# A change to a kernel

A Trainium2 kernel in Tile. Each change is traced through the code before it is run; then its result is given, and at the end why.

## The inputs

From the reference program:

~~~python
D_MODEL = 1024
BATCH = 1
SEQ = 2048
DEPTH = 1
CONV_CH = D_MODEL
CONV_K = 3
GMLP_CH = D_MODEL
GMLP_GROUPS = 8
GMLP_GROUP_CH = GMLP_CH // GMLP_GROUPS
CHUNK = 128
MEM_LEN = 256
XA_HEADS = 4
XA_HEAD_DIM = D_MODEL // XA_HEADS
XA_WIDTH = XA_HEADS * XA_HEAD_DIM
N_BRANCH = 3
W_IN_SIZES = (CONV_CH, CONV_CH, CONV_CH, GMLP_CH, GMLP_CH, XA_WIDTH, N_BRANCH * D_MODEL)
W_IN_COLS = sum(W_IN_SIZES)
W_IN_SPLITS = tuple(int(s) for s in np.cumsum(W_IN_SIZES)[:-1])
N_EXPERTS = 32
TOP_K = 4
D_FF = D_MODEL
SWIGLU_LIMIT = 7.0
SWIGLU_ALPHA = 1.702
LN_EPS = 1e-5
DEEPNORM_ALPHA = (2 * DEPTH) ** 0.25
DEEPNORM_BETA = (8 * DEPTH) ** -0.25
kernel_name = "hybrid_conv_gmlp_xattn_moe_deepnorm"
_first_inputs = setup_inputs
_narrow_inputs = setup_inputs
~~~

The reference program's inputs, by name, type and shape:

~~~text
x: float32 [1, 2048, 1024]
mem: float32 [1, 256, 1024]
w_in: float32 [1, 1024, 9216]
b_gate: float32 [1, 3072]
conv_w: float32 [1, 3, 1024]
gmlp_ws: float32 [1, 8, 128, 128]
gmlp_b: float32 [1, 8, 128]
gmlp_ln_g: float32 [1, 1024]
gmlp_ln_b: float32 [1, 1024]
mem_ln_g: float32 [1, 1024]
mem_ln_b: float32 [1, 1024]
w_kv: float32 [1, 1024, 2048]
w_conv_proj: float32 [1, 1024, 1024]
w_gmlp_proj: float32 [1, 1024, 1024]
w_xa_proj: float32 [1, 1024, 1024]
w_out: float32 [1, 1024, 1024]
ln1_g: float32 [1, 1024]
ln1_b: float32 [1, 1024]
w_router: float32 [1, 1024, 32]
b_router: float32 [1, 32]
w_gate_up: float32 [1, 32, 1024, 2048]
b_gate_up: float32 [1, 32, 2048]
w_down: float32 [1, 32, 1024, 1024]
b_down: float32 [1, 32, 1024]
ln2_g: float32 [1, 1024]
ln2_b: float32 [1, 1024]
~~~

## The kernel

This version passes the check below. Parts that the changes do not touch are left out, as marked.

~~~python
from contextlib import ExitStack
import concourse.bass as bass
import concourse.tile as tile
from concourse import mybir
from concourse.bass import ds
from concourse.masks import make_identity
from concourse._compat import with_exitstack
F32 = mybir.dt.float32
F32R = mybir.dt.float32r
BF16 = mybir.dt.bfloat16
I32 = mybir.dt.int32
U32 = mybir.dt.uint32
# ... lines 13 to 15 left out
PSUM = bass.MemoryType.PSUM
P = 128
D = 1024
KT = D // P
SEQ = 2048
TC = 512
NCHUNK = SEQ // TC
# ... lines 23 to 28 left out
UC = 256
NU = D // UC
# ... lines 31 to 33 left out
DUMMY = P
NROW = SEQ + DUMMY
LW = 32
LU = SEQ // P + 1
LSH = 12
NBLK = SEQ * TOPK // P + NE
CAPS = (552, 532, 476, 460, 416, 372, 344, 332, 324, 308, 304, 300, 288, 284, 272, 260,
        216, 212, 208, 196, 188, 188, 184, 176, 176, 160, 112, 104, 96, 80, 64, 52)
HALF = NE // 2
ORDER = tuple(r for i in range(HALF) for r in (NE - 1 - i, i))
COL_CB, COL_CC, COL_CH, COL_GU, COL_GV, COL_Q, COL_G = (i * D for i in range(7))
class Kern:
    def __init__(self, ctx, tc, a, out, dbg=None):
        self.ctx, self.tc, self.nc, self.a, self.out, self.dbg = ctx, tc, tc.nc, a, out, dbg or {}
        self.items = []
        self.bg = []
        self.scat = None
    def split(self, hi, lo, src):
# ... lines 52 to 58 stand in the diff
            self.nc.sync.dma_start(raw, src.rearrange("(k p) c -> p k c", p=P))
        return raw
    def half_unit(self):
        i, self.nhalf = self.nhalf, (self.nhalf + 1) % self.whalves
        wp, tag, bufs = (self.wp, "", 3) if i < 3 else (self.wp2, "2", self.whalves - 3)
        hi = wp.tile([P, KT // 2, UC], F32R, tag="whi" + tag, name="whi", bufs=bufs)
        lo = wp.tile([P, KT // 2, UC], F32R, tag="wlo" + tag, name="wlo", bufs=bufs)
        return hi, lo
    def split_half(self, raw, q):
        hi, lo = self.half_unit()
        self.split(hi, lo, raw[:, q * 4 : q * 4 + 4, :])
        return hi, lo
    def item(self, src, pe, epi=None, split=None):
        self.items.append((src, pe, epi, split or self.split_half))
    def run_items(self):
        items, self.items = self.items, []
        n = len(items)
        raws, parts = {}, {}
        wi = [i for i in range(n) if items[i][0] is not None]
        nl = ns = 0
        def load(upto):
            nonlocal nl
            while nl < min(upto, len(wi)):
                raws[wi[nl]] = self.load_unit(items[wi[nl]][0])
                nl += 1
# ... lines 84 to 102 stand in the diff
                self.bg.pop(0)()
            if items[i][2] is not None:
                items[i][2](ps)
    def mm_ch(self, parts, xh, xl, n, name="mm"):
        ps = self.pp.tile([P, 2, 512], F32, tag="mm", name=name)
        te = self.nc.tensor
        for q in range(2):
            hi, lo = parts[q]
            for ct in range(2):
                cs = slice(ct * P, ct * P + P)
                for k in range(4):
# ... lines 114 to 117 left out
                    te.matmul(o, hi[:, k, cs], xh[:, kk, :], start=first, stop=False)
                    te.matmul(o, hi[:, k, cs], xl[:, kk, :], start=False, stop=False)
                    te.matmul(o, lo[:, k, cs], xh[:, kk, :], start=False, stop=last)
        return ps
    def mm_tok(self, parts, xh, xl, name="mt"):
        ps = self.pp.tile([P, TT, UC], F32, tag="mm", name=name)
        te = self.nc.tensor
        for q in range(2):
            hi, lo = parts[q]
            for t in range(TT):
                tsl = slice(t * P, t * P + P)
# ... lines 129 to 137 left out
    def rstd(self, pool, v, n, name):
        ve = self.nc.vector
        hv = pool.tile([P, n], F32, tag=f"hv{n}", name="hv_" + name, bufs=2)
        ve.tensor_scalar(hv, v, EPS, None, ALU.add)
# ... lines 142 to 144 left out
        ve.tensor_scalar(y.bitcast(I32), s.bitcast(I32), -1.0, float(0x5F3759DF), ALU.mult, ALU.add)
        ve.tensor_scalar(hv, hv, -0.5, None, ALU.mult)
        for _ in range(3):
            ve.tensor_tensor(s, y, y, ALU.mult)
            ve.tensor_tensor(s, s, hv, ALU.mult)
            ve.scalar_tensor_tensor(y, s, 1.5, y, ALU.add, ALU.mult)
        return y
    def ln_stats(self, pool, x, mv, name):
        ve = self.nc.vector
# ... lines 154 to 157 left out
    def ln_affine(self, x, mean, rs, g, b):
        ve = self.nc.vector
        ve.scalar_tensor_tensor(x, x, mean, g, ALU.subtract, ALU.mult)
        ve.scalar_tensor_tensor(x, x, rs, b, ALU.mult, ALU.add)
# ... lines 162 to 165 left out
        self.bgate = cp.tile([P, 3 * KT], F32, name="bgate")
        self.convw = cp.tile([P, 3, KT], F32, name="convw")
        self.gam = cp.tile([P, KT], F32, name="gam")
        self.bet = cp.tile([P, KT], F32, name="bet")
        for j in range(3):
            nc.gpsimd.dma_start(self.convw[:, j, :], a["conv_w"][0, j].rearrange("(k p) -> p k", p=P), allow_slow_non_contiguous=True)
        nc.gpsimd.dma_start(self.bgate, a["b_gate"][0].rearrange("(k p) -> p k", p=P), allow_slow_non_contiguous=True)
        nc.gpsimd.dma_start(self.gam, a["gmlp_ln_g"][0].rearrange("(k p) -> p k", p=P), allow_slow_non_contiguous=True)
        nc.gpsimd.dma_start(self.bet, a["gmlp_ln_b"][0].rearrange("(k p) -> p k", p=P), allow_slow_non_contiguous=True)
# ... lines 175 to 181 stand in the diff
        self.ident = self.cp.tile([P, P], F32, name="ident")
# ... lines 183 to 188 stand in the diff
            self.pp = c2.enter_context(tc.tile_pool(name="pp", bufs=3, space=PSUM))
            self.pt = c2.enter_context(tc.tile_pool(name="pt", bufs=2, space=PSUM))
            self.wst = pa.tile([P, 2, KT, P], F32R, name="wst")
            self.b2 = pa.tile([P, KT, P], F32, name="b2")
            self.halo = pa.tile([P, KT, 2], F32, name="halo")
            self.bst = pa.tile([3 * NE, D], F32R, name="bst")
            self.gtt = pa.tile([3 * NE, TC], F32R, name="gtt")
            self.wr = pa.tile([P, KT, 2, NE], F32R, name="wr")
            self.brt = pa.tile([P, NE], F32, name="brt")
# ... lines 198 to 207 left out
            while self.bg:
                self.bg.pop(0)()
        with ExitStack() as c3:
            self.moe(c3)
# ... lines 212 to 217 left out
    def tr_psum(self, name):
        return self.pt.tile([P, 512], F32, tag="tr", name=name)
    def load_x(self, c):
        self.xm = self.pa.tile([P, TT, D], F32, tag="big", name="xm")
        for t in range(TT):
            row = c * TC + t * P
            self.nc.gpsimd.dma_start(self.xm[:, t, :], self.a["x"][0, row : row + P, :])
    def x_transpose(self, k):
        pt = self.tr_psum("xT")
        for t in range(TT):
            self.nc.tensor.transpose(pt[:, t * P : t * P + P], self.xm[:, t, k * P : k * P + P], self.ident)
        self.split(self.xh[:, k, :], self.xl[:, k, :], pt)
    def setup_tasks(self):
        nc, a, pa = self.nc, self.a, self.pa
        te, ve, se, gp = nc.tensor, nc.vector, nc.scalar, nc.gpsimd
        S = {}
        def load_mem():
            S["m"] = pa.tile([P, TT, D], F32, tag="Bh", name="mr")
            gp.dma_start(S["m"][:, 0:2, :], a["mem"][0].rearrange("(t p) d -> p t d", p=P))
# ... lines 237 to 244 left out
        def mem_tr():
            mt = pa.tile([P, 2, KT, MEM], F32R, tag="M", name="memT")
            self.mth, self.mtl = mt[:, 0], mt[:, 1]
            for k in range(0, KT, 2):
                pt = self.tr_psum("mT")
                for j in range(2):
                    for t in range(2):
                        te.transpose(pt[:, j * MEM + t * P : j * MEM + t * P + P], S["m"][:, t, (k + j) * P : (k + j) * P + P], self.ident)
                self.split(self.mth[:, k : k + 2, :], self.mtl[:, k : k + 2, :], pt.rearrange("p (j m) -> p j m", j=2))
# ... lines 254 to 256 left out
        def load_ws():
            S["w"] = pa.tile([P, KT, P], F32, tag="t4", name="wsr", bufs=2)
            gp.dma_start(S["w"], a["gmlp_ws"][0].rearrange("g t s -> t g s"))
            gp.affine_select(S["w"], S["w"], [[0, KT], [-1, P]], ALU.is_ge, 0.0, base=0, channel_multiplier=1)
            wrt = S["wr"] = pa.tile([P, KT, NE], F32, tag="u", name="wrt", bufs=1)
            gp.dma_start(wrt, a["w_router"][0].rearrange("(k p) e -> p k e", p=P))
            self.bcast_row(self.brt, a["b_router"][0])
        def ws_tr():
            self.split(self.wr[:, :, 0, :], self.wr[:, :, 1, :], S["wr"])
            S["f"] = pa.tile([P, KT, P], F32, tag="t4", name="wsf", bufs=2)
            for g in range(0, KT, 4):
                pt = self.tr_psum("wsT")
                for j in range(4):
                    te.transpose(pt[:, j * P : j * P + P], S["w"][:, g + j, :], self.ident)
                se.activation(S["f"][:, g : g + 4, :], pt.rearrange("p (g t) -> p g t", g=4), AF.Copy)
            self.split(self.wst[:, 0], self.wst[:, 1], S["f"])
            S["gb"] = pa.tile([P, KT, P], F32, tag="acc", name="gb")
            gp.dma_start(S["gb"], a["gmlp_b"][0].rearrange("g t -> (g t)").partition_broadcast(P))
        def ws_sum():
            ones = pa.tile([P, P], F32, tag="u", name="ones", bufs=1)
            ve.memset(ones, 1.0)
            for g in range(0, KT, 4):
                pr = self.tr_psum("rs")
                te.matmul(pr, ones, S["f"][:, g : g + 4, :].rearrange("p g t -> p (g t)"), start=True, stop=True)
                for j in range(4):
                    ve.scalar_tensor_tensor(self.b2[:, g + j, :], pr[:, j * P : j * P + P], self.bet[:, g + j : g + j + 1], S["gb"][:, g + j, :], ALU.mult, ALU.add)
        def load_bias():
            bd = S["bd"] = pa.tile([3 * NE, D], F32, tag="t4", name="bd", bufs=2)
            for i in range(3):
                gp.dma_start(bd[i * NE : i * NE + NE, :], a["b_down"][0])
        def bias():
            bd = S["bd"]
            se.activation(self.bst, bd, AF.Copy)
            mid = slice(NE, 2 * NE)
            bl = pa.tile([3 * NE, D], F32, tag="t4", name="bl", bufs=2)
# ... lines 292 to 294 left out
    def setup_items(self):
        nc, a, pa = self.nc, self.a, self.pa
        te, se = nc.tensor, nc.scalar
# ... lines 298 to 302 left out
        for which in range(2):
            for j in range(NU):
                c0 = which * D + j * UC
                self.item(a["w_kv"][0][:, c0 : c0 + UC], lambda w: self.mm_ch(w, self.mth, self.mtl, MEM), kv_epi(which, j))
        wq = {}
        def q_tr(h):
            def pe(raws):
                raw = raws[0]
                t = wq[h] = pa.tile([P, 2, 2, D], F32R, tag=("big", "M")[h % 2], name="wqT")
                for d in range(2):
                    for c4 in range(2):
                        pt = self.tr_psum("wqT")
                        for j in range(4):
                            te.transpose(pt[:, j * P : j * P + P], raw[:, c4 * 4 + j, d * P : d * P + P], self.ident)
                        cs = slice(c4 * 512, c4 * 512 + 512)
                        self.split(t[:, 0, d, cs], t[:, 1, d, cs], pt)
# ... lines 319 to 321 left out
        def q_mm(h):
            t = wq.pop(h)
            for c4 in range(2):
                stage = pa.tile([P, 4, HD], F32, tag="t4", name="mstage", bufs=2)
                for c2 in range(2):
                    ps = self.pp.tile([P, 2, 512], F32, tag="mm", name="mq")
                    for j in range(2):
                        c = c4 * 4 + c2 * 2 + j
                        o = ps[:, j, :HD]
                        cs = slice(c * P, c * P + P)
                        for d in range(2):
                            kk = 2 * h + d
                            te.matmul(o, t[:, 0, d, cs], self.kth[:, kk, :], start=d == 0, stop=False)
                            te.matmul(o, t[:, 0, d, cs], self.ktl[:, kk, :], start=False, stop=False)
                            te.matmul(o, t[:, 1, d, cs], self.kth[:, kk, :], start=False, stop=d == 1)
                    se.activation(stage[:, c2 * 2 : c2 * 2 + 2, :], ps[:, :, :HD], AF.Copy, scale=HD ** -0.5)
                nc.gpsimd.dma_start(self.md[c4 * 512 : c4 * 512 + 512, h * HD : h * HD + HD].rearrange("(k p) c -> p k c", p=P), stage)
        for h in range(HEADS):
            self.item(a["w_in"][0][:, COL_Q + h * HD : COL_Q + h * HD + HD], q_tr(h), None, split=lambda raw, q: raw)
        def v_pe(j):
            def pe(parts):
                for h2 in range(2):
                    stage = pa.tile([P, 4, UC], F32, tag="t4", name="vstage", bufs=2)
                    hi, lo = parts[h2]
                    for hh in range(2):
                        h = 2 * h2 + hh
                        ps = self.pp.tile([P, 2, 512], F32, tag="mm", name="mvv")
                        for mt in range(2):
                            o = ps[:, mt, :UC]
                            ms = slice(mt * P, mt * P + P)
# ... lines 352 to 357 left out
                        se.activation(stage[:, 2 * hh : 2 * hh + 2, :], ps[:, :, :UC], AF.Copy)
                    nc.gpsimd.dma_start(self.vd[h2 * 512 : h2 * 512 + 512, j * UC : j * UC + UC].rearrange("(k p) c -> p k c", p=P), stage)
# ... lines 360 to 362 left out
        for j in range(NU):
            self.item(a["w_xa_proj"][0][:, j * UC : j * UC + UC], v_pe(j))
    def routing_init(self):
        nc, tc, cp = self.nc, self.tc, self.cp
        gp, ve = nc.gpsimd, nc.vector
        self.lists = tc.dram_tile([NE * P * LW, 2], I32, name="lists")
        pa = self.pa
        lt = pa.tile([P, NE // 2, LU, 2], I32, tag="t4", name="lt", bufs=2)
        gp.memset(lt, 0.0)
        gp.iota(lt[:, :, :, 0], [[0, NE // 2], [0, LU]], base=SEQ, channel_multiplier=1)
        lv = self.lists.rearrange("(e p t) w -> p e (t w)", e=NE, p=P)
        for h in range(2):
            gp.dma_start(lv[:, h * NE // 2 : (h + 1) * NE // 2, : 2 * LU], lt.rearrange("p e t w -> p e (t w)"))
# ... lines 376 to 382 stand in the diff
        self.ones_b = cp.tile([P, P], BF16, name="ones_b")
        ve.memset(self.ones_b, 1.0)
        gp.affine_select(self.lower, self.ones_b, [[1, P]], ALU.is_gt, 0.0, base=0, channel_multiplier=-1)
        self.pad = cp.tile([P, 1], F32, name="pad")
        self.cum = cp.tile([P, NE], F32, name="cum")
        ve.memset(self.cum, 0.0)
    def router(self, t, th, tl):
        nc = self.nc
        te, ve = nc.tensor, nc.vector
# ... lines 392 to 401 left out
        ve.tensor_tensor(lg, ps[:, :NE], self.brt, ALU.add)
        ve.tensor_tensor(lg, ps[:, NE : 2 * NE], lg, ALU.add)
# ... lines 404 to 406 left out
        ve = self.nc.vector
# ... lines 408 to 411 left out
    def route_tasks(self, c, ts):
        nc, sm = self.nc, self.sm
        te, ve, se, gp = nc.tensor, nc.vector, nc.scalar, nc.gpsimd
        n, t0 = len(ts), ts[0]
        sl = slice(t0, t0 + n)
        S = {}
        def choose():
            gt = S["gt"] = sm.tile([P, n, TOPK], F32, tag="gt", name="gt")
            ve.tensor_tensor(gt, self.v8[:, sl, :TOPK], self.v8[:, sl, 0:1].to_broadcast([P, n, TOPK]), ALU.subtract)
            se.activation(gt, gt, AF.Exp)
# ... lines 422 to 431 left out
            ve.tensor_reduce(sel, eq.rearrange("p t k e -> p t e k"), AX.X, ALU.add)
            ve.tensor_copy(selb, sel.rearrange("p t e -> p (t e)"))
            for t in range(n):
                ve.tensor_copy(cumb[:, t * NE : t * NE + NE], self.cum)
                ve.tensor_tensor(self.cum, self.cum, sel[:, t, :], ALU.add)
        def place():
            eq, gt = S["eq"], S["gt"]
            ps = self.tr_psum("pos")
# ... lines 440 to 447 left out
            ve.tensor_reduce(pf, pq, AX.X, ALU.add)
# ... lines 449 to 455 left out
            ve.tensor_reduce(sg, gt, AX.X, ALU.add)
# ... lines 457 to 459 left out
            gp.iota(ent[:, :, :, 0], [[P, n], [0, TOPK]], base=c * TC + t0 * P, channel_multiplier=1)
            for t in range(n):
                for k in range(TOPK):
                    gp.memset(self.pad, 0.0)
                    i = gp.indirect_dma_start(
                        out=self.lists[:], out_offset=bass.IndirectOffsetOnAxis(ap=dst[:, t, k : k + 1], axis=0),
                        in_=ent[:, t, k, :], in_offset=None)
                    if self.scat is not None:
# ... lines 468 to 475 left out
            ve.tensor_reduce(g, pq.rearrange("p t k e -> p t e k"), AX.X, ALU.add)
            se.activation(gs[:, :, 0, :].bitcast(F32R), g, AF.Copy)
            ve.tensor_copy(gs[:, :, 1, :], gs[:, :, 0, :])
            ve.tensor_tensor(gs[:, :, 2, :], g, gs[:, :, 0, :], ALU.subtract)
        def spread():
            gs = S["gs"]
            pt = self.tr_psum("gT")
            for t in range(n):
                te.transpose(pt[: 3 * NE, t * P : t * P + P], gs[:, t].rearrange("p h e -> p (h e)"), self.ident)
            se.activation(self.gtt[:, t0 * P : (t0 + n) * P], pt[: 3 * NE, : n * P], AF.Copy)
        return [choose, place, spread]
    def yacc_init(self, c, t, r):
        nc = self.nc
        for q in range(2):
            ps = self.tr_psum("gb")
            nc.tensor.matmul(ps, self.gtt[:, t * P : t * P + P], self.bst[:, q * 512 : q * 512 + 512], start=True, stop=True)
# ... lines 492 to 498 stand in the diff
        cp = self.cp
        cb = sm.tile([P, NE], BF16, tag="cb", name="cb")
        ve.tensor_copy(cb, self.cum)
        ps = self.tr_psum("cnt")
        te.matmul(ps[:, :NE], self.ones_b, cb, start=True, stop=True)
        cnt = cp.tile([P, NE], F32, name="cnt")
        ve.tensor_copy(cnt, ps[:, :NE])
        key = cp.tile([P, NE], F32, name="key")
        ve.tensor_scalar(key, cnt, float(NE), None, ALU.mult)
# ... lines 508 to 511 left out
        ve.tensor_reduce(col[:, 0:1], tmp, AX.X, ALU.add)
        ve.tensor_tensor(tmp, cnt[:NE, :], self.ident[:NE, :NE], ALU.mult)
        ve.tensor_reduce(col[:, 1:2], tmp, AX.X, ALU.add)
        ve.tensor_scalar(tmp, key[:NE, :], col[:, 0:1], None, ALU.is_gt)
        ve.tensor_reduce(col[:, 2:3], tmp, AX.X, ALU.add)
        onehot = cp.tile([NE, NE], F32, name="onehot")
        ve.tensor_scalar(onehot, self.iota_e[:NE, :], col[:, 2:3], None, ALU.is_equal)
        lhs = cp.tile([NE, NE], F32, name="rlhs")
        ve.memset(lhs, 0.0)
        gp.iota(lhs[:, 0:1], [[0, 1]], base=0, channel_multiplier=1, allow_small_or_imprecise_dtypes=True)
        self.iota_c = lhs[:, 0:1]
        pe = self.tr_psum("eid")
        te.matmul(pe[:NE, :NE], lhs, onehot, start=True, stop=True)
        self.eid = cp.tile([1, NE], I32, name="eid")
# ... lines 526 to 540 stand in the diff
            if i == 0:
                e.fetch()
                for t in range(e.T):
# ... lines 544 to 560 stand in the diff
        caps = cp.tile([NE, NE], F32, name="caps")
        for r in range(NE):
            gp.memset(caps[:, r : r + 1], float(CAPS[r]))
        v = cp.tile([NE, 8], F32, name="ov")
        vi = cp.tile([NE, 2], I32, name="ovi")
        vb = cp.tile([NE, 2], BF16, name="ovb")
        cap, over, base, top, off = (v[:, i : i + 1] for i in range(5))
        ve.tensor_tensor(caps, caps, self.onehot, ALU.mult)
        ve.tensor_reduce(cap, caps, AX.X, ALU.add)
        ve.tensor_tensor(over, self.rcol[:, 1:2], cap, ALU.subtract)
        ve.tensor_scalar(over, over, 0.0, float(P - 1), ALU.max, ALU.add)
# ... lines 572 to 579 left out
        ve.tensor_tensor(top, base, over, ALU.add)
        ve.tensor_scalar(off, base, float(-P), None, ALU.mult)
        ve.tensor_tensor(off, off, cap, ALU.add)
        blk = cp.tile([NE, NBLK], F32, name="blk")
        gp.iota(blk, [[1, NBLK]], base=0, channel_multiplier=0, allow_small_or_imprecise_dtypes=True)
# ... lines 585 to 588 left out
        ve.tensor_scalar(mk[:, 1, :], blk, float(P), off, ALU.mult, ALU.add)
# ... lines 590 to 593 left out
        pt = self.tr_psum("ovt")
        te.matmul(pt[:, : 3 * NBLK], ones, mk.rearrange("e a b -> e (a b)"), start=True, stop=True)
        self.tabs = cp.tile([P, NBLK], F32, name="tabs")
        self.tabe = cp.tile([P, NBLK], I32, name="tabe")
        ve.tensor_copy(self.tabs, pt[:, NBLK : 2 * NBLK])
        ve.tensor_copy(self.tabe, pt[:, 2 * NBLK : 3 * NBLK])
        tot = cp.tile([1, 2], F32, name="tot")
        toti = cp.tile([1, 1], I32, name="toti")
        ve.tensor_reduce(tot[:, 0:1], pt[0:1, :NBLK], AX.X, ALU.add)
        ve.tensor_copy(toti, tot[:, 0:1])
        self.iota_p = cp.tile([P, 1], F32, name="iota_p")
# ... lines 605 to 632 stand in the diff
                e.gate_epi(ps, j)
            elif kind == "u":
                e.up_epi(ps, j)
            else:
                e.down_epi(ps, j)
        self.item((e, kind, j), pe, epi)
    def final(self, c4):
        nc, a = self.nc, self.a
        ve, se, gp = nc.vector, nc.scalar, nc.gpsimd
        pf = c4.enter_context(self.tc.tile_pool(name="pf", bufs=1))
        g = pf.tile([P, D], F32, name="ln2g")
        b = pf.tile([P, D], F32, name="ln2b")
        self.bcast_row(g, a["ln2_g"][0])
        self.bcast_row(b, a["ln2_b"][0])
# ... lines 647 to 653 stand in the diff
            rs = self.rstd(pf, mv[:, :, 1], G, "2")
            nm = pf.tile([P, G], F32, tag="nm", name="nm", bufs=2)
            ve.scalar_tensor_tensor(nm, mv[:, :, 0], -1.0, rs, ALU.mult, ALU.mult)
            for t in range(G):
                se.activation(y[:, t, :], y[:, t, :], AF.Identity, bias=nm[:, t : t + 1], scale=rs[:, t : t + 1])
                ve.tensor_tensor(y[:, t, :], y[:, t, :], g, ALU.mult)
                gp.tensor_tensor(y[:, t, :], y[:, t, :], b, ALU.add)
                row = (t0 + t) * P
                nc.scalar.dma_start(self.out[0, row : row + P, :], y[:, t, :])
class Chunk:
    def __init__(self, k, c):
        self.k, self.c = k, c
    def wcol(self, base, j):
        return self.k.a["w_in"][0][:, base + j * UC : base + j * UC + UC]
# ... lines 668 to 671 left out
    def emit(self, nxt):
        k, c = self.k, self.c
        a = k.a
        last = nxt is None
        if c == 0:
            early, late = k.setup_tasks()
            k.bg += early
# ... lines 679 to 681 left out
        for j in range(1, NU):
            for w in ("cc", "ch", "cb"):
                self.conv_item(w, j)
        if c == 0:
            k.item(None, lambda w: k.bg.extend(late))
            k.setup_items()
        for j in range(NU):
            k.item(self.wcol(COL_GV, j), self.zt, self.gv_epi(j))
        self.projections(0, a["w_conv_proj"][0], "y", range(NU))
        for j in range(NU):
# ... lines 692 to 694 left out
        self.projections(1, a["w_gmlp_proj"][0], "gm", range(NU))
        self.projections(2, k.vd, "pr", range(NU - 2))
        self.gate_item(2, NU - 2)
        self.gate_item(2, NU - 1)
        if not last:
            self.proj_item(2, k.vd, "pr", NU - 2, lambda: nxt.transposes(range(0, KT // 2)))
            self.proj_item(2, k.vd, "pr", NU - 1, lambda: nxt.transposes(range(KT // 2, KT)))
            nxt.conv_item("cc", 0)
            nxt.conv_item("ch", 0)
            for j in range(NU):
                k.item(a["w_out"][0][:, j * UC : j * UC + UC], lambda w: k.mm_tok(w, *self.mg), self.out_epi(j))
        else:
            self.wo = [None] * NU
            self.proj_item(2, k.vd, "pr", NU - 2)
            self.wo_item(0)
            self.wo_item(1)
            self.proj_item(2, k.vd, "pr", NU - 1)
# ... lines 712 to 723 left out
    def ch_epi(self, j):
        k, pa, ve, se = self.k, self.k.pa, self.k.nc.vector, self.k.nc.scalar
        def epi(ps):
            self.acc = pa.tile([P, 2, TC], F32, tag="acc", name="acc")
            for ct in range(2):
# ... lines 729 to 734 left out
                se.activation(acc, u[:, 2:], AF.Copy, scale=k.convw[:, 2, kk : kk + 1])
                ve.scalar_tensor_tensor(acc, u[:, 1 : TC + 1], k.convw[:, 1, kk : kk + 1], acc, ALU.mult, ALU.add)
                ve.scalar_tensor_tensor(acc, u[:, 0:TC], k.convw[:, 0, kk : kk + 1], acc, ALU.mult, ALU.add)
        return epi
    def cb_epi(self, j):
        k, ve = self.k, self.k.nc.vector
# ... lines 741 to 749 left out
    def gv_epi(self, j):
        k = self.k
        def epi(ps):
            if j == 0:
                self.gv = k.pa.tile([P, TT, D], F32, tag="big", name="gv")
            k.nc.scalar.activation(self.gv[:, :, j * UC : j * UC + UC], ps, AF.Gelu_apprx_tanh)
            if j == NU - 1:
                k.bg += [lambda t=t: self.gv_ln(t) for t in range(TT)]
        return epi
    def gv_ln(self, t):
        k, ve = self.k, self.k.nc.vector
# ... lines 761 to 768 left out
    def gate_item(self, b, j):
        self.k.item(self.wcol(COL_G + b * D, j), self.zx, self.gate_epi(b, j))
    def proj_item(self, b, w, src, j, extra=None):
# ... lines 772 to 777 left out
        k.item(w[:, j * UC : j * UC + UC], pe, self.proj_epi(b, j))
# ... lines 779 to 795 left out
    def proj_epi(self, b, j):
        k, ve = self.k, self.k.nc.vector
        def epi(ps):
# ... lines 799 to 803 left out
            for ct in range(2):
# ... lines 805 to 809 left out
                else:
                    ve.tensor_tensor(g, ps[:, ct, :], g, ALU.mult)
                    ve.tensor_tensor(m, m, g, ALU.add)
                if b == 2:
                    k.split(self.mg[0][:, kk, :], self.mg[1][:, kk, :], m)
            if b == 2 and j == NU - 1:
                self.r = k.pa.tile([P, TT, D], F32, tag="M", name="r")
                k.nc.gpsimd.dma_start(self.r, k.a["x"][0, self.c * TC : self.c * TC + TC].rearrange("(t p) d -> p t d", p=P))
                self.lw = k.pa.tile([P, 2, D], F32, tag="big", name="lw")
# ... lines 819 to 821 left out
    def gu_pe(self, j):
        k, te = self.k, self.k.nc.tensor
        def pe(w):
            ps = self.zx(w)
            fs = []
            for ct in range(2):
                g = 2 * j + ct
                f = k.tr_psum("f")
                gs = slice((g % 4) * P, (g % 4) * P + P)
# ... lines 831 to 836 left out
                fs.append(f)
            return ps, fs
        return pe
    def gu_epi(self, j):
        k, ve, se = self.k, self.k.nc.vector, self.k.nc.scalar
        def epi(r):
# ... lines 843 to 846 left out
            se.activation(gs, ps, AF.Gelu_apprx_tanh)
            for ct in range(2):
                kk = 2 * j + ct
                t = k.pa.tile([P, TT, P], F32, tag="u", name="ft", bufs=1)
                ve.scalar_tensor_tensor(
                    t, fs[ct].rearrange("p (n t) -> p n t", n=TT), k.gam[:, kk : kk + 1],
                    k.b2[:, kk : kk + 1, :].to_broadcast([P, TT, P]), ALU.mult, ALU.add)
# ... lines 854 to 857 left out
    def sc_epi(self, h):
        k, ve, se = self.k, self.k.nc.vector, self.k.nc.scalar
        def epi(ps):
            if h == 0:
                self.p = k.pa.tile([P, TT, D], F32, tag="big", name="probs")
# ... lines 863 to 865 left out
            for t in range(TT):
                se.activation(self.p[:, t, h * HD : h * HD + HD], ps[:, t, :], AF.Exp, bias=nm[:, t : t + 1], accum_out=sm[:, t : t + 1])
# ... lines 868 to 871 left out
            k.bg.append(lambda: self.p_tr(h))
        return epi
    def p_tr(self, h):
# ... lines 875 to 877 left out
        for mt in range(2):
            kk = 2 * h + mt
            pt = k.tr_psum("pT")
            for t in range(TT):
                k.nc.tensor.transpose(pt[:, t * P : t * P + P], self.p[:, t, kk * P : kk * P + P], k.ident)
            k.split(self.pr[0][:, kk, :], self.pr[1][:, kk, :], pt)
# ... lines 884 to 889 left out
    def out_epi(self, j):
        k, ve = self.k, self.k.nc.vector
        def epi(ps):
            r = self.r[:, :, j * UC : j * UC + UC]
            ve.scalar_tensor_tensor(r, r, ALPHA, ps, ALU.mult, ALU.add)
            if j == NU - 1:
# ... lines 896 to 900 left out
                for t in range(TT + 1):
                    k.bg.append(lambda t=t: norm(t))
                    if t < TT:
                        k.bg.append(lambda t=t: self.x1_tr(t))
                k.bg += k.route_tasks(self.c, range(TT))
                for h in range(2):
                    k.bg.append(lambda h=h: [k.yacc_init(self.c, t, self.r) for t in (2 * h, 2 * h + 1)])
        return epi
    def wo_item(self, j):
        k = self.k
        def split(raw, q):
# ... lines 912 to 918 left out
            else:
                self.x1s = k.slot("B")
                hi, lo = (p[:, : KT // 2, UC:] for p in self.x1s)
            k.split(hi, lo, raw[:, q * 4 : q * 4 + 4, :])
            self.wo[j] = self.wo[j] or []
            self.wo[j].append((hi, lo))
            return hi, lo
        k.item(k.a["w_out"][0][:, j * UC : j * UC + UC], lambda w: None, None, split=split)
    def last_pe(self, t):
        k, te = self.k, self.k.nc.tensor
        def pe(_):
            ps = k.pp.tile([P, NU, UC], F32, tag="mm", name="lo")
            xh, xl = self.mg
            tsl = slice(t * P, t * P + P)
            for q in range(2):
                for j in range(NU):
# ... lines 935 to 950 left out
    def last_epi(self, t):
        k, ve = self.k, self.k.nc.vector
        def epi(ps):
            r = self.r[:, t, :]
            ve.scalar_tensor_tensor(r, r, ALPHA, ps.rearrange("p j c -> p (j c)"), ALU.mult, ALU.add)
# ... lines 956 to 971 left out
    def ln1(self, t):
# ... lines 973 to 978 left out
        row = self.c * TC + t * P
        k.nc.gpsimd.dma_start(k.x1d[row : row + P, :], x)
    def x1_tr(self, t):
# ... lines 982 to 984 left out
            if not last:
                self.x1s = k.slot("B")
            self.x1t = {}
        x = self.r[:, t, :]
        i = t % 2 if last else t
        h, l = self.x1t[t] = tuple(p[:, :, i * P : i * P + P] for p in self.x1s)
        for kk in range(0, KT, 4):
            pt = k.tr_psum("x1T")
            for j in range(4):
# ... lines 994 to 1000 stand in the diff
        self.T = -(-C // P)
        self.m = C - (self.T - 1) * P
        self.half = self.m <= P // 2
        self.F = (self.T - 1) * P if self.half else C
        self.mw = self.m if self.T == 1 else max(self.m, 97)
        self.FW = self.F if self.half else (self.T - 1) * P + self.mw
        self.two = C < 256
# ... lines 1008 to 1013 stand in the diff
        self.biases()
        self.lst = k.sm.tile([P, SEQ // P, 2], I32, tag="lst", name="lst", bufs=3)
        src = k.lists.rearrange("(e p t) w -> e p (t w)", e=NE, p=P)[ds(self.reg, 1), :, : 2 * (LU - 1)]
        nc.sync.dma_start(self.lst.rearrange("p t w -> p (t w)"), src.rearrange("a p x -> (a p) x"))
    def biases(self):
# ... lines 1019 to 1025 stand in the diff
        k, nc = self.k, self.k.nc
        ve = nc.vector
        self.reg = nc.sync.value_load(k.tabe[0:1, ds(i, 1)], min_val=0, max_val=NE - 1)
        self.biases()
        dst = k.sm.tile([P, 1], I32, tag="odst", name="odst")
        pi = k.sm.tile([P, 1], I32, tag="opi", name="opi")
        ph = k.sm.tile([P, 1], I32, tag="oph", name="oph")
        st = k.sm.tile([P, 1], F32, tag="ost", name="ost")
        ve.tensor_copy(st, k.tabs[:, ds(i, 1)])
        ve.tensor_copy(dst, k.tabe[:, ds(i, 1)])
        ve.tensor_tensor(st, st, k.iota_p, ALU.add)
# ... lines 1037 to 1039 left out
        self.lst = k.sm.tile([P, 1, 2], I32, tag="olst", name="olst")
        nc.gpsimd.indirect_dma_start(
            out=self.lst[:, 0, :], out_offset=None, in_=k.lists[:],
            in_offset=bass.IndirectOffsetOnAxis(ap=dst[:], axis=0))
    def src(self, kind, j):
        a = self.k.a
        if kind == "d":
            w = a["w_down"][0][ds(self.reg, 1), :, j * UC : j * UC + UC]
        else:
            c0 = (kind == "u") * D + j * UC
            w = a["w_gate_up"][0][ds(self.reg, 1), :, c0 : c0 + UC]
# ... lines 1051 to 1053 left out
    def gather(self, t):
        k, nc = self.k, self.k.nc
        m = self.rows(t)
        xg = self.xg[t] = k.px.tile([P, D], F32, tag="xg", name="xg", bufs=2)
        nc.gpsimd.indirect_dma_start(
            out=xg[:m, :], out_offset=None, in_=k.x1d[:],
            in_offset=bass.IndirectOffsetOnAxis(ap=self.lst[:m, t, 0:1], axis=0))
    def prep(self, t):
        k, nc = self.k, self.k.nc
        m = self.rows(t)
        xg = self.xg.pop(t)
        for h in range(0, KT, 4):
            pt = k.tr_psum("xsT").rearrange("p (j t) -> p j t", j=4)
            for j in range(4):
                nc.tensor.transpose(pt[:, j, :m], xg[:m, (h + j) * P : (h + j) * P + P], k.ident[:m, :m])
            cs = slice(t * P, t * P + m)
            k.split(self.xs[:, h : h + 4, 0, cs], self.xs[:, h : h + 4, 1, cs], pt[:, :, :m])
    def up(self, parts, kind, j):
        k, te = self.k, self.k.nc.tensor
        C, xs = self.C, self.xs
        pss = [k.pp.tile([P, 2, 512], F32, tag="mm", name="up") for _ in self.sub]
        for q in range(2):
            hi, lo = parts[q]
            for (s0, s1), ps in zip(self.sub, pss):
                for ct in range(2):
                    cs = slice(ct * P, ct * P + P)
                    for kk in range(4):
                        kg = q * 4 + kk
                        first, last = kg == 0, kg == KT - 1
                        if self.two:
                            o = ps[:, ct, : 2 * C]
                            xv = xs[:, kg, :, :].rearrange("p h c -> p (h c)")
                            te.matmul(o, hi[:, kk, cs], xv, start=first, stop=False)
                            te.matmul(ps[:, ct, :C], lo[:, kk, cs], xs[:, kg, 0, :], start=False, stop=last)
                        else:
                            o = ps[:, ct, : s1 - s0]
                            te.matmul(o, hi[:, kk, cs], xs[:, kg, 0, s0:s1], start=first, stop=False)
                            te.matmul(o, hi[:, kk, cs], xs[:, kg, 1, s0:s1], start=False, stop=False)
                            te.matmul(o, lo[:, kk, cs], xs[:, kg, 0, s0:s1], start=False, stop=last)
        return pss
    def biased(self, t, ps, ct, b, hi_lim, lo_lim, n):
        ve, se = self.k.nc.vector, self.k.nc.scalar
        C = self.C
        if self.two:
            se.activation(t, ps[:, ct, C : 2 * C], AF.Identity, bias=b)
            ve.tensor_tensor(t, ps[:, ct, :C], t, ALU.add)
            if lo_lim is None:
# ... lines 1101 to 1103 left out
        else:
            ve.tensor_scalar(t, ps[:, ct, :n], b, hi_lim, ALU.add, ALU.min)
    def gate_epi(self, pss, j):
        k, se = self.k, self.k.nc.scalar
        X2 = k.px.tile([P, 2, self.C], F32, tag="X", name="X")
        self.X = []
        for (s0, s1), ps in zip(self.sub, pss):
            n = s1 - s0
            X = X2[:, :, s0:s1]
            for ct in range(2):
                b = self.bgu[:, 2 * j + ct : 2 * j + ct + 1]
                self.biased(X[:, ct, :n], ps, ct, b, LIMIT, None, n)
            se.activation(X[:, :, :n], X[:, :, :n], AF.Gelu_apprx_sigmoid)
            self.X.append(X)
    def up_epi(self, pss, j):
        k, ve = self.k, self.k.nc.vector
        if j == 0:
            n = KT * 2 * self.FW
            flat = k.px.tile([P, n + self.half * KT * P], F32R, tag="act" + self.cls, name="act")
# ... lines 1123 to 1129 left out
        for (s0, s1), ps, X in zip(self.sub, pss, self.X):
            n = s1 - s0
            for ct in range(2):
                kk = 2 * j + ct
                b = self.bgu[:, KT + kk : KT + kk + 1]
                t = k.px.tile([P, 512], F32, tag="ut", name="ut", bufs=2)
# ... lines 1136 to 1147 left out
    def down(self, parts, j):
        k, te = self.k, self.k.nc.tensor
        T = self.T
        pss = [k.pp.tile([P, 4, UC], F32, tag="mm", name="dn") for _ in range(-(-T // 4))]
        for q in range(2):
            hi, lo = parts[q]
            for t in range(T):
                ps = pss[t // 4]
                half = self.half and t == T - 1
                m = self.mw if t == T - 1 else P
                for kk in range(4):
                    kg = q * 4 + kk
                    first = kg == 0 and t % 2 == 0
                    last = kg == KT - 1 and (t % 2 == 1 or t == T - 1)
# ... lines 1162 to 1165 left out
                        te.matmul(o, av, lo[:, kk, :], start=False, stop=last)
                    else:
                        o = ps[:m, t % 4, :]
                        ah, al = (self.act[:, kg, h, t * P : t * P + m] for h in range(2))
                        te.matmul(o, ah, hi[:, kk, :], start=first, stop=False)
                        te.matmul(o, ah, lo[:, kk, :], start=False, stop=False)
                        te.matmul(o, al, hi[:, kk, :], start=False, stop=last)
        return pss
    def down_epi(self, pss, j):
# ... lines 1175 to 1183 stand in the diff
            g = self.lst[:m, t, 1:2].bitcast(F32)
            y = self.yr[:m, t, cs]
            if self.half and t == T - 1:
                lo = k.px.tile([P // 2, UC], F32, tag="ut", name="dlo", bufs=2)
                ve.tensor_copy(lo[:m, :], ps[P // 2 : P // 2 + m, t % 4, :])
                ve.tensor_tensor(lo[:m, :], ps[:m, t % 4, :], lo[:m, :], ALU.add)
# ... lines 1190 to 1200 stand in the diff
    k = Kern(ctx, tc, a, out, dbg)
    with tc.manual_schedule():
        k.phase_a()
_INS = [
    "x", "mem", "w_in", "b_gate", "conv_w", "gmlp_ws", "gmlp_b", "gmlp_ln_g", "gmlp_ln_b", "mem_ln_g", "mem_ln_b",
    "w_kv", "w_conv_proj", "w_gmlp_proj", "w_xa_proj", "w_out", "ln1_g", "ln1_b", "w_router", "b_router",
    "w_gate_up", "b_gate_up", "w_down", "b_down", "ln2_g", "ln2_b",
]
def kernel(**inputs):
# ... lines 1210 to 1214 left out
    for name in _INS:
        arr = _np.ascontiguousarray(inputs[name])
        arrays[f"in_{name}"] = arr
        args[name] = nc.dram_tensor(f"in_{name}", arr.shape, mybir.dt.from_np(arr.dtype), kind="ExternalInput").ap()
    out = nc.dram_tensor("out", (1, SEQ, D), F32, kind="ExternalOutput").ap()
# ... lines 1220 to 1223 left out
~~~

## The check

Each version is built for the chip and then run in the instruction-level simulator with its race detector on. The run must end, and the outputs must be finite and agree with the reference within bounds. A version can fail by a data race, a semaphore race, a deadlock, NaN or inf, wrong values, a read of memory that it has not written, or a refusal by the build. The simulator fills memory that was never written with NaN and refuses most reads of bytes that still belong to an earlier tile. Tile gives a tile its slot at its first write; tiles of one tag take their slots in the order in which the code first writes them, while other ready work may be reordered; a deadlock over slots is found when the kernel is built.

## Change 1, to the kernel above

~~~diff
--- before.py
+++ after.py
@@ -52,7 +52,9 @@
         self.nc.scalar.activation(hi, src, AF.Copy)
         self.nc.vector.tensor_tensor(lo, src, hi.bitcast(F32), ALU.subtract)
     def load_unit(self, src):
-        raw = self.wp.tile([P, KT, UC], F32, tag="raw", name="raw", bufs=2)
+        i, self.nraw = self.nraw, (self.nraw + 1) % self.wraws
+        wp, tag, bufs = (self.wp, "", 2) if i < 2 else (self.wp2, "2", self.wraws - 2)
+        raw = wp.tile([P, KT, UC], F32, tag="raw" + tag, name="raw", bufs=bufs)
         if isinstance(src, tuple):
             self.nc.sync.dma_start(raw, src[0].src(*src[1:]))
         else:
@@ -84,19 +86,20 @@
         def split(upto):
             nonlocal ns
             while ns < min(upto, 2 * len(wi)):
+                load(ns // 2 + self.wraws)
                 i = wi[ns // 2]
                 parts.setdefault(i, []).append(items[i][3](raws[i], ns % 2))
                 if ns % 2:
                     raws.pop(i)
                 ns += 1
-        load(2)
+        load(self.wraws)
         split(2)
         done = 0
         for i in range(n):
             if items[i][0] is not None:
                 done += 1
                 split(2 * done + self.whalves - 3)
-                load(ns // 2 + 2)
+                load(ns // 2 + self.wraws)
                 split(2 * done + max(2, self.whalves - 2))
             ps = items[i][1](parts.pop(i, None))
             if self.bg:
@@ -175,7 +178,7 @@
     def phase_a(self):
         nc, tc, a = self.nc, self.tc, self.a
         self.x1d = tc.dram_tile([NROW, D], F32, name="x1d")
-        self.yacc = tc.dram_tile([NROW, D], F32, name="yacc")
+        self.yacc = [tc.dram_tile([NROW, D // 2], F32, name=f"yacc{h}") for h in range(2)]
         self.md = tc.dram_tile([D, D], F32, name="md")
         self.vd = tc.dram_tile([D, D], F32, name="vd")
         self.cp = self.ctx.enter_context(tc.tile_pool(name="const", bufs=1))
@@ -183,6 +186,7 @@
         make_identity(nc, self.ident)
         self.wp = self.ctx.enter_context(tc.tile_pool(name="wp", bufs=1))
         self.whalves, self.nhalf = 3, 0
+        self.wraws, self.nraw = 2, 0
         with ExitStack() as c2:
             self.pa = pa = c2.enter_context(tc.tile_pool(name="pa", bufs=1))
             self.sm = c2.enter_context(tc.tile_pool(name="sm", bufs=1))
@@ -376,7 +380,8 @@
         z = pa.tile([P, D], F32, tag="acc", name="z")
         gp.memset(z, 0.0)
         gp.dma_start(self.x1d[SEQ:NROW, :], z)
-        gp.dma_start(self.yacc[SEQ:NROW, :], z)
+        for h in range(2):
+            gp.dma_start(self.yacc[h][SEQ:NROW, :], z[:, : D // 2])
         self.iota_e = cp.tile([P, NE], F32, name="iota_e")
         gp.iota(self.iota_e, [[1, NE]], base=0, channel_multiplier=0, allow_small_or_imprecise_dtypes=True)
         self.lower = cp.tile([P, P], BF16, name="lower")
@@ -492,7 +497,8 @@
             x = r[:, t, q * 512 : q * 512 + 512]
             nc.vector.scalar_tensor_tensor(x, x, ALPHA, ps, ALU.mult, ALU.add)
         row = c * TC + t * P
-        nc.gpsimd.dma_start(self.yacc[row : row + P, :], r[:, t, :])
+        for h in range(2):
+            nc.gpsimd.dma_start(self.yacc[h][row : row + P, :], r[:, t, h * 512 : h * 512 + 512])
     def rank(self):
         nc, sm = self.nc, self.sm
         te, ve, se, gp = nc.tensor, nc.vector, nc.scalar, nc.gpsimd
@@ -526,15 +532,18 @@
         ve.tensor_copy(self.eid, pe[0:1, :NE])
         self.rcol, self.onehot = col, onehot
     def moe(self, c3):
-        nc, tc, a = self.nc, self.tc, self.a
-        te, ve, se, gp = nc.tensor, nc.vector, nc.scalar, nc.gpsimd
+        tc = self.tc
         self.sm = c3.enter_context(tc.tile_pool(name="sm2", bufs=1))
+        self.pp = c3.enter_context(tc.tile_pool(name="pp2", bufs=3, space=PSUM))
+        self.pt = c3.enter_context(tc.tile_pool(name="pt2", bufs=2, space=PSUM))
         self.px = c3.enter_context(tc.tile_pool(name="px", bufs=1))
         self.wp2 = c3.enter_context(tc.tile_pool(name="wp2", bufs=1))
-        self.whalves, self.nhalf = 5, 0
-        self.pp = c3.enter_context(tc.tile_pool(name="pp2", bufs=3, space=PSUM))
-        self.pt = c3.enter_context(tc.tile_pool(name="pt2", bufs=2, space=PSUM))
-        exps = [Expert(self, i, r) for i, r in enumerate(ORDER)]
+        self.whalves, self.nhalf = 7, 0
+        self.wraws, self.nraw = 2, 0
+        self.experts()
+        self.overflow()
+    def experts(self):
+        exps = [Expert(self, r) for r in ORDER]
         for i, e in enumerate(exps):
             prev = exps[i - 1] if i else None
             nxt = exps[i + 1] if i + 1 < len(exps) else None
@@ -544,17 +553,15 @@
                     e.gather(t)
                 for t in range(e.T):
                     e.prep(t)
-            for j in range(NU):
-                self.eitem(e, "g", j, nxt)
-                self.eitem(e, "u", j, nxt)
-                if prev is not None:
-                    self.eitem(prev, "d", j, nxt)
+            steps = [(x, kind, j) for j in range(NU) for x, kind in ((e, "g"), (e, "u"), (prev, "d")) if x is not None]
+            todo = nxt.schedule(len(steps)) if nxt is not None else {}
+            for n, (x, kind, j) in enumerate(steps):
+                self.eitem(x, kind, j, todo.get(n, ()))
         for j in range(NU):
-            self.eitem(exps[-1], "d", j, None)
+            self.eitem(exps[-1], "d", j)
         self.run_items()
         while self.bg:
             self.bg.pop(0)()
-        self.overflow()
     def overflow(self):
         nc, tc, cp = self.nc, self.tc, self.sm
         te, ve, se, gp = nc.tensor, nc.vector, nc.scalar, nc.gpsimd
@@ -605,28 +612,26 @@
         gp.iota(self.iota_p, [[0, 1]], base=0, channel_multiplier=1, allow_small_or_imprecise_dtypes=True)
         n = nc.values_load(toti[0:1, 0:1], min_val=0, max_val=NBLK)
         with tc.For_i(0, n, 1) as i:
-            e = Expert(self, 1, None)
+            e = Expert(self, None)
             e.xs = self.px.tile([P, KT, 2, P], F32R, tag="xsb", name="xs")
             e.xg = {}
             e.fetch_block(i)
             e.gather(0)
             e.prep(0)
             for j in range(NU):
-                self.eitem(e, "g", j, None)
-                self.eitem(e, "u", j, None)
+                self.eitem(e, "g", j)
+                self.eitem(e, "u", j)
             for j in range(NU):
-                self.eitem(e, "d", j, None)
+                self.eitem(e, "d", j)
             self.run_items()
-    def eitem(self, e, kind, j, nxt):
+    def eitem(self, e, kind, j, todo=()):
         def pe(w):
-            if kind == "g" and nxt is not None:
-                if j == 0:
-                    nxt.fetch()
-                else:
-                    n = -(-nxt.T // 3)
-                    for t in range((j - 1) * n, min(j * n, nxt.T)):
-                        nxt.gather(t)
-                        self.bg.append(lambda t=t: nxt.prep(t))
+            for after, f in todo:
+                if not after:
+                    f()
+            late = [f for after, f in todo if after]
+            if late:
+                self.bg.append(lambda: [f() for f in late])
             return e.down(w, j) if kind == "d" else e.up(w, kind, j)
         def epi(ps):
             if kind == "g":
@@ -647,7 +652,8 @@
         G = 2
         for t0 in range(0, SEQ // P, G):
             y = pf.tile([P, G, D], F32, tag="y", name="y", bufs=4)
-            nc.sync.dma_start(y, self.yacc[t0 * P : (t0 + G) * P, :].rearrange("(t p) d -> p t d", p=P))
+            for h in range(2):
+                nc.sync.dma_start(y[:, :, h * 512 : h * 512 + 512], self.yacc[h][t0 * P : (t0 + G) * P, :].rearrange("(t p) d -> p t d", p=P))
             mv = pf.tile([P, G, 2], F32, tag="mv", name="mv", bufs=2)
             for t in range(G):
                 self.ln_stats(pf, y[:, t, :], mv[:, t, :], "2")
@@ -994,7 +1000,7 @@
                 k.nc.tensor.transpose(pt[:, j * P : j * P + P], x[:, (kk + j) * P : (kk + j) * P + P], k.ident)
             k.split(h[:, kk : kk + 4, :], l[:, kk : kk + 4, :], pt.rearrange("p (j t) -> p j t", j=4))
 class Expert:
-    def __init__(self, k, pos, r):
+    def __init__(self, k, r):
         self.k, self.r = k, r
         self.cls = "a" if r is not None and r < HALF else "b"
         C = self.C = P if r is None else CAPS[r]
@@ -1008,6 +1014,15 @@
         n = 1 if C <= 512 else 2
         h = -(-C // n // 4) * 4
         self.sub = [(i * h, min(C, i * h + h)) for i in range(n)]
+    def schedule(self, n):
+        todo = {i: [] for i in range(n)}
+        todo[0].append((False, self.fetch))
+        for t in range(self.T):
+            g = min(1 + 2 * t, n - 4 + t // 2)
+            p = min(4 + 2 * t, n - 1)
+            todo[g].append((False, lambda t=t: self.gather(t)))
+            todo[p].append((True, lambda t=t: self.prep(t)))
+        return todo
     def fetch(self):
         k, nc, a = self.k, self.k.nc, self.k.a
         self.reg = nc.sync.value_load(k.eid[0:1, self.r : self.r + 1], min_val=0, max_val=NE - 1)
@@ -1019,7 +1034,7 @@
         k, nc, a = self.k, self.k.nc, self.k.a
         self.bgu = k.sm.tile([P, 2 * KT], F32, tag="bgu", name="bgu", bufs=3)
         nc.sync.dma_start(self.bgu, a["b_gate_up"][0][ds(self.reg, 1), :].rearrange("a (k p) -> p (a k)", p=P), allow_slow_non_contiguous=True)
-        nc.vector.tensor_scalar(self.bgu[:, KT:], self.bgu[:, KT:], 1.0, None, ALU.add)
+        nc.gpsimd.tensor_scalar(self.bgu[:, KT:], self.bgu[:, KT:], 1.0, None, ALU.add)
         self.xs = k.px.tile([P, KT, 2, self.C], F32R, tag="xs" + self.cls, name="xs")
         self.xg = {}
     def fetch_block(self, i):
@@ -1175,9 +1190,9 @@
         k, nc = self.k, self.k.nc
         ve, se, gp = nc.vector, nc.scalar, nc.gpsimd
         T = self.T
-        if j == 0:
-            self.yr = k.px.tile([P, T, D], F32, tag="yr" + self.cls, name="yr")
-        cs = slice(j * UC, j * UC + UC)
+        if j % 2 == 0:
+            self.yr = k.px.tile([P, T, D // 2], F32, tag="yr" + self.cls, name="yr")
+        cs = slice(j % 2 * UC, j % 2 * UC + UC)
         for t in range(T):
             ps = pss[t // 4]
             m = self.rows(t)
@@ -1190,11 +1205,11 @@
                 se.activation(y, lo[:m, :], AF.Copy, scale=g)
             else:
                 se.activation(y, ps[:m, t % 4, :], AF.Copy, scale=g)
-        if j == NU - 1:
+        if j % 2:
             for t in range(T):
                 m = self.rows(t)
                 gp.indirect_dma_start(
-                    out=k.yacc[:], out_offset=bass.IndirectOffsetOnAxis(ap=self.lst[:m, t, 0:1], axis=0),
+                    out=k.yacc[j // 2][:], out_offset=bass.IndirectOffsetOnAxis(ap=self.lst[:m, t, 0:1], axis=0),
                     in_=self.yr[:m, t, :], in_offset=None, compute_op=ALU.add)
 @with_exitstack
 def tile_kernel(ctx: ExitStack, tc: tile.TileContext, a, out, dbg=None):
~~~

### Trace

1. Hunks in order.
 - `load_unit`: tag "raw" becomes "raw"/"raw2", chosen by `nraw`/`wraws`.
 - `run_items`: a `load` inside `split`; prefetch depth is now `wraws`.
 - `phase_a`: `yacc` becomes two DRAM tiles [NROW, 512]; `wraws, nraw = 2, 0`.
 - `routing_init`, `yacc_init`: two DMAs in place of one.
 - `moe`: pool order changes, `whalves` 5→7, split into `experts` and `overflow`.
 - `experts`, `eitem`, `schedule`: gathers and preps are spread over steps.
 - `final`: two loads per `y`.
 - `Expert.__init__` loses `pos`.
 - `biases`: the +1 on `bgu` moves from Vector to GpSimd.
 - `down_epi`: `yr` is [P, T, 512], reallocated for each pair of j.

2. Raw slots. With `wraws = 2`, i is 0 or 1, so the tag is always "raw" with bufs 2; "raw2" with bufs 0 is never formed. `nraw` is set in `phase_a` beside `nhalf`, before the printed item runs.

3. Is the load inside `split` ever too early or too late? Phase A has `whalves` 3. The start gives `load(2)` and ns = 2. At done=1, `split(2)` does nothing, `load(3)` runs, then `split(4)` calls `load(3)` twice, idle. At done=2: `load(4)`, `split(6)`, `load(4)` again. Phase A is unchanged.
 In moe at done=1, `split(6)` runs ns = 2..5. ns=4 needs raw 2, and `load(4)` supplies raws 2 and 3. Raw 3 takes raw 1's slot, whose two reads (ns = 2, 3) are already emitted. Without the inner load, `raws[i]` would be a KeyError, so the line is needed and present.

4. Half slots. Before item d (counted from 1), the last call is `split(2d + 5)`, while items up to d-1 have freed 2(d-1) halves. Live halves are 2d+5-(2d-2) = 7: three in `wp`, four in `wp2` (`self.wraws` plays no part; bufs is `whalves - 3` = 4). At d=2, half 7 takes half 0's slot, which item 0 has read. For the last items `2 * len(wi)` clamps ns.
 After 384 expert items `nhalf` is 768 mod 7 = 5; the loop body starts there. Seven consecutive cyclic indices still contain three below 3 and four above, so no oversubscription.

5. Does a weight load use `nxt.reg` before `fetch` sets it? The largest load at item d is `load(d + 4)`, index d+3, four beyond the current item. `fetch` is in step 0 of the previous expert, which has 8 or 12 steps. At index 0 loads reach 4, and expert 1 starts at 8. Closed.

6. Schedule by hand. ORDER begins 31, 0, 30, 1. Expert 31 has no `prev`, so n = 8 while rank 0 (C=552, T=5) is prepared.
 - Gathers: min(1,4)=1, min(3,4)=3, min(5,5)=5, min(7,5)=5, min(9,6)=6.
 - Preps: 4, 6, 7, 7, 7.
 For n=12 and T=5, gathers are 1, 3, 5, 7, 9 and preps 4, 6, 8, 10, 11. Each step appends one background function, and `self.bg.pop(0)()` runs it after that step's matmuls. Preps therefore finish before the next expert's first item.

7. xg has two slots. Under n=12, gather 2 at step 5 follows prep 0 at step 4, and so on. Under n=8, gather 3 at step 5 is emitted while tiles 1 and 2 are unread: prep 1 comes at step 6, and gather 4 at step 6 needs prep 2 at step 7. Is that a slot deadlock?
 The wait sits on the GpSimd queue. Prep 1 needs gather 1 (earlier on that queue), a "tr" bank, and ACT/DVE for `split`. Steps 5–7 have only gate and up items: weights come on sync, results go through ACT and DVE, and there is no `down_epi`, so no scatter behind the blocked gather. Prep 1 runs, gather 3 proceeds, step 7 reads tile 2, gather 4 proceeds, then preps 3 and 4. No cycle.
 A write emitted before the reader that frees its slot also occurs for the Q items: `split=lambda raw, q: raw` leaves the raw's reads to `pe`, while `load(ns // 2 + 2)` before it has claimed the same slot. The build accepts that shape in the passing version.

8. lst and bgu have three slots each: prev, e, nxt. The new fetch takes the slot of an expert whose last scatter was emitted at the previous step 11. Sync waits on GpSimd there, but that scatter's weights were loaded earlier. The GpSimd `tensor_scalar` waits for the sync bgu DMA, which depends only on earlier work. Operands are SBUF fp32, so the no-PSUM rule is untouched. xs of nxt has prev's class, whose xs was last read by its own up items.

9. yr, one slot per class. j=0 allocates, j=1 scatters both 256-column halves to `yacc[0]`; j=2 must wait for those scatters, j=3 goes to `yacc[1]`. The gather at step 5 precedes the j=1 scatter on GpSimd, yet it waits only for prep 0 of step 4. No cycle. In the loop, down j=0..3 follow the same pattern with T=1.
 The Trainium skill's DMA page warns that accumulating DMAs on the same bytes lose updates unless completion is awaited; here every scatter writes a tracked DRAM tile, and each half has its own tile, so Tile orders same-half scatters. Different halves share no bytes.

10. DRAM coverage. Rows 0–2047 of both halves come from `yacc_init` (columns 0–511, 512–1023), rows 2048–2175 from z. `final` fills both halves of `y` before `ln_stats`. Shapes [P,2,512] match. A row index on a 512-wide tensor steps 512 elements, matching `yr[:m, t, :]`.

11. Space, bytes per partition in moe.
 - wp: 16384 + 24576 = 40960. wp2: 32768.
 - px: xsa 35328, xsb 13824, xg 8192, X 4416, acta (8192+1024)·4 = 36864, actb 16·225·4 = 14400, yra 10240, yrb 4096, ut 4096; 131456.
 - Sum 205184. Constants come to about 2.4 KB, and sm2 to about 3.9 KB.
 Near 211.4 KB against about 212,800 (the SBUF page's about 208 KiB usable). Net growth is +16384 - 14336 = +2048. It fits by about 1.4 KB, but lines 508–511 and most of 572–593 and 1123–1147 are left out, so this remains the open risk. PSUM: 3·2 + 2 = 8 banks, unchanged by the pool reorder.

12. Names. Both `Expert(...)` calls drop `pos`; lines 1008–1013, which might have used it, are partly unseen. `todo` and `late` bind per call, and `t=t` binds t.

13. Weighing. No certain fault appears. The riskiest new access is gather 3 of rank 0 at step 5, closed by the prep order at steps 6 and 7. SBUF space is the remaining doubt, which would be a build refusal. The forecast is a pass.

Verdict before the run: it passes the check (chance of passing: 79 in 100).

### Result

The version passed the check.

## Why change 1 passed

A near version read memory that it had not written, or went out of bounds:

~~~text
RuntimeError: Attempt to read data for sbuf tensor xs_20212 (id: 1700) accessed memory that's potentially conflicting with
  - lw_19249 (line 823, id: 1617)
~~~

From that version to this one:

~~~diff
--- before.py
+++ after.py
@@ -628,8 +628,9 @@
         def pe(w):
             for after, f in todo:
-                if after:
-                    self.bg.append(f)
-                else:
+                if not after:
                     f()
+            late = [f for after, f in todo if after]
+            if late:
+                self.bg.append(lambda: [f() for f in late])
             return e.down(w, j) if kind == "d" else e.up(w, kind, j)
         def epi(ps):
~~~

The most fragile point is the expert prepared while only 8 steps run. For the first expert `prev` is None, and rank 0 (C=552, T=5) is next. With n = 8, `p = min(4 + 2 * t, n - 1)` gives preps at steps 4, 6, 7, 7, 7. `run_items` pops one `self.bg` entry per item.

In the near version each prep was its own entry. Step 4 popped prep 0, step 6 prep 1 and step 7 only prep 2. Preps 3 and 4 stayed queued, to be popped after rank 0's first and second items. `up` for its first gate item would therefore read xs columns 384 to 551 before any write. The message fits: a read of an xs tensor met bytes of `lw`, a phase A tile. The message does not name the expert, but the two versions differ only where one step holds several preps, and in this kernel only rank 0's step 7 does, so the tile is rank 0's xs.

Here `self.bg.append(lambda: [f() for f in late])` makes a step's preps one entry, popped after that step's `pe`, so all five finish by step 7. With 12 steps the preps of T=5 fall on 4, 6, 8, 10, 11, one each. The deciding rules come from the code, one pop per item, and from the check, which refuses most reads of an earlier tile's bytes, this read of xs among them. The near version on a chip: not run.

The trace in hindsight. Step 6 decided it: preps "4, 6, 7, 7, 7" and one background function per step, which holds for the steps that have preps; the others append none.

Step 3 is false at "`load(4)` supplies raws 2 and 3": the inner load at ns=2 is already `load(3)`, which supplies raw 2, so `load(4)` at ns=4 adds raw 3 only. Step 12 is false at "are partly unseen": lines 1008 to 1013 are printed whole in the diff and do not use `pos`.

Step 9 assumed that Tile orders same-half scatters; `down_epi` prints no dependency of its own between them. Step 11's constants and sm2 totals were estimates with left-out lines. The pass settles the space doubt and the slot deadlock of step 7 for the build. It settles nothing about scatter order on a chip.

To carry over. When a change schedules producers as background tasks popped one per item, count appends and pops for the shortest step list, where clamping piles several onto the last step, and check that all of a consumer's producers have been popped before the first consumer.
